# Rework of the closing stage: last down-projection columns, final norm and store split across engines, plus earlier loads of the last compression weights and two small schedule moves

A Trainium2 kernel in raw Bass, reviewed for correctness before it was run.

## The reference

~~~python
import jax, jax.numpy as jnp
from jax import lax
import numpy as np
D_MODEL = 1024
BATCH = 1
SEQ = 1024
DEPTH = 1
CONV_CH = D_MODEL // 2
CONV_K = 3
N_HEADS = 8
HEAD_DIM = (D_MODEL // 2) // N_HEADS
N_KV_HEADS = 2
GQA = N_HEADS // N_KV_HEADS
N_BRANCH = 3
CMP_BLOCK = 32
CMP_STRIDE = 16
CMP_HIDDEN = 256
SEL_BLOCK = 64
SEL_TOP = 16
WINDOW = 512
Q_BLOCK = 128
D_FF = ((8 * D_MODEL // 3 + 255) // 256) * 256
NORM_EPS = 1e-6
kernel_name = "hymba_conv_nsa_alibi_block"
def _proj_sizes():
    kv = N_KV_HEADS * HEAD_DIM
    return [CONV_CH, CONV_CH, CONV_CH, N_HEADS * HEAD_DIM, kv, kv, kv, kv, kv, kv, N_HEADS * N_BRANCH]
def _split_points():
    return [int(v) for v in np.cumsum(_proj_sizes())[:-1]]
def _rmsnorm(x, g):
    xf = x.astype(jnp.float32)
    y = xf * lax.rsqrt(jnp.mean(xf * xf, axis=-1, keepdims=True) + NORM_EPS)
    return (y * g.astype(jnp.float32)).astype(x.dtype)
def _masked_softmax(s, mask):
    s = jnp.where(mask, s, -jnp.inf)
    m = jnp.max(s, axis=-1, keepdims=True)
    m = jnp.where(jnp.isfinite(m), m, 0.0)
    e = jnp.where(mask, jnp.exp(s - m), 0.0)
    return e / jnp.maximum(jnp.sum(e, axis=-1, keepdims=True), 1e-30)
def _alibi_slopes():
    h = jnp.arange(1, N_HEADS + 1, dtype=jnp.float32)
    return jnp.exp2(-8.0 * h / N_HEADS)
def _short_conv(b_gate, c_gate, h, conv_w):
    u = c_gate * h
    up = jnp.pad(u, ((0, 0), (CONV_K - 1, 0), (0, 0)))
    S = u.shape[1]
    conv = sum(conv_w[i] * up[:, i:i + S] for i in range(CONV_K))
    return b_gate * conv
def _compress(k, pos, w1, w2):
    B, S = k.shape[:2]
    nc = (S - CMP_BLOCK) // CMP_STRIDE + 1
    idx = CMP_STRIDE * jnp.arange(nc)[:, None] + jnp.arange(CMP_BLOCK)[None, :]
    blk = k[:, idx] + pos[None, None, :, None, :]
    blk = blk.transpose(0, 1, 3, 2, 4).reshape(B, nc, N_KV_HEADS, CMP_BLOCK * HEAD_DIM)
    return jax.nn.gelu(blk @ w1) @ w2
def _nsa(q, k_cmp, v_cmp, k_sel, v_sel, k_win, v_win, gates,
         k_cmp_pos, k_cmp_w1, k_cmp_w2, v_cmp_pos, v_cmp_w1, v_cmp_w2):
    B, S = q.shape[:2]
    f32 = jnp.float32
    scale = HEAD_DIM ** -0.5
    slopes = _alibi_slopes().reshape(N_KV_HEADS, GQA)[None, :, :, None, None]
    kc = _compress(k_cmp, k_cmp_pos, k_cmp_w1, k_cmp_w2)
    vc = _compress(v_cmp, v_cmp_pos, v_cmp_w1, v_cmp_w2)
    nc = kc.shape[1]
    c_start = CMP_STRIDE * jnp.arange(nc)
    c_end = c_start + CMP_BLOCK - 1
    n_sel = S // SEL_BLOCK
    n_top = min(SEL_TOP, n_sel)
    s_start = SEL_BLOCK * jnp.arange(n_sel)
    ov = jnp.minimum(c_end[:, None] + 1, s_start[None, :] + SEL_BLOCK) - jnp.maximum(c_start[:, None], s_start[None, :])
    overlap = jnp.clip(ov, 0).astype(f32) / CMP_BLOCK
    ks_blk = k_sel.reshape(B, n_sel, SEL_BLOCK, N_KV_HEADS, HEAD_DIM).transpose(0, 3, 1, 2, 4)
    vs_blk = v_sel.reshape(B, n_sel, SEL_BLOCK, N_KV_HEADS, HEAD_DIM).transpose(0, 3, 1, 2, 4)
    bi = jnp.arange(B)[:, None, None, None]
    ki = jnp.arange(N_KV_HEADS)[None, :, None, None]
    kw_pad = jnp.pad(k_win, ((0, 0), (WINDOW, 0), (0, 0), (0, 0)))
    vw_pad = jnp.pad(v_win, ((0, 0), (WINDOW, 0), (0, 0), (0, 0)))
    nq = S // Q_BLOCK
    qb = q.reshape(B, nq, Q_BLOCK, N_KV_HEADS, GQA, HEAD_DIM).transpose(1, 0, 2, 3, 4, 5)
    gb = gates.reshape(B, nq, Q_BLOCK, N_KV_HEADS, GQA, N_BRANCH).transpose(1, 0, 2, 3, 4, 5)
    starts = jnp.arange(nq, dtype=jnp.int32) * Q_BLOCK
    def block(args):
        qi, gi, q0 = args
        t = q0 + jnp.arange(Q_BLOCK, dtype=jnp.int32)
        dist_c = (t[:, None] - c_end[None, :]).astype(f32)
        s_c = jnp.einsum('bqkgd,bnkd->bkgqn', qi, kc).astype(f32) * scale - slopes * dist_c
        p_c = _masked_softmax(s_c, dist_c >= 0)
        o_c = jnp.einsum('bkgqn,bnkd->bqkgd', p_c.astype(vc.dtype), vc)
        imp = jnp.einsum('bkgqn,nj->bkqj', p_c, overlap)
        jblk = jnp.arange(n_sel)[None, :]
        imp = jnp.where(s_start[None, :] > t[:, None], -jnp.inf, imp)
        forced = (jblk == 0) | (jblk == (t[:, None] // SEL_BLOCK))
        imp = jnp.where(forced, jnp.inf, imp)
        _, idx = lax.top_k(imp, n_top)
        k_g = ks_blk[bi, ki, idx].reshape(B, N_KV_HEADS, Q_BLOCK, n_top * SEL_BLOCK, HEAD_DIM)
        v_g = vs_blk[bi, ki, idx].reshape(B, N_KV_HEADS, Q_BLOCK, n_top * SEL_BLOCK, HEAD_DIM)
        pos = (idx[..., None] * SEL_BLOCK + jnp.arange(SEL_BLOCK)).reshape(B, N_KV_HEADS, Q_BLOCK, n_top * SEL_BLOCK)
        dist_s = (t[None, None, :, None] - pos).astype(f32)[:, :, None]
        s_s = jnp.einsum('bqkgd,bkqmd->bkgqm', qi, k_g).astype(f32) * scale - slopes * dist_s
        p_s = _masked_softmax(s_s, dist_s >= 0)
        o_s = jnp.einsum('bkgqm,bkqmd->bqkgd', p_s.astype(v_g.dtype), v_g)
        kwi = lax.dynamic_slice_in_dim(kw_pad, q0, Q_BLOCK + WINDOW, axis=1)
        vwi = lax.dynamic_slice_in_dim(vw_pad, q0, Q_BLOCK + WINDOW, axis=1)
        kpos = q0 - WINDOW + jnp.arange(Q_BLOCK + WINDOW, dtype=jnp.int32)
        dist_w = t[:, None] - kpos[None, :]
        mask_w = (dist_w >= 0) & (dist_w < WINDOW) & (kpos[None, :] >= 0)
        s_w = jnp.einsum('bqkgd,bskd->bkgqs', qi, kwi).astype(f32) * scale - slopes * dist_w.astype(f32)
        p_w = _masked_softmax(s_w, mask_w)
        o_w = jnp.einsum('bkgqs,bskd->bqkgd', p_w.astype(vwi.dtype), vwi)
        return gi[..., 0:1] * o_c + gi[..., 1:2] * o_s + gi[..., 2:3] * o_w
    out = lax.map(block, (qb, gb, starts))
    return out.transpose(1, 0, 2, 3, 4, 5).reshape(B, S, N_HEADS * HEAD_DIM)
def setup_inputs(seed: int = 0) -> dict:
    key = jax.random.key(seed)
    ks = jax.random.split(key, 20)
    nrm = jax.random.normal
    d_in = sum(_proj_sizes())
    f = jnp.float32
    return {
        "x": nrm(ks[0], (BATCH, SEQ, D_MODEL), f),
        "norm1_g": 1.0 + 0.1 * nrm(ks[1], (DEPTH, D_MODEL), f),
        "w_in": nrm(ks[2], (DEPTH, D_MODEL, d_in), f) * D_MODEL ** -0.5,
        "conv_w": nrm(ks[3], (DEPTH, CONV_K, CONV_CH), f) * CONV_K ** -0.5,
        "k_cmp_pos": 0.1 * nrm(ks[4], (DEPTH, CMP_BLOCK, HEAD_DIM), f),
        "k_cmp_w1": nrm(ks[5], (DEPTH, CMP_BLOCK * HEAD_DIM, CMP_HIDDEN), f) * (CMP_BLOCK * HEAD_DIM) ** -0.5,
        "k_cmp_w2": nrm(ks[6], (DEPTH, CMP_HIDDEN, HEAD_DIM), f) * CMP_HIDDEN ** -0.5,
        "v_cmp_pos": 0.1 * nrm(ks[7], (DEPTH, CMP_BLOCK, HEAD_DIM), f),
        "v_cmp_w1": nrm(ks[8], (DEPTH, CMP_BLOCK * HEAD_DIM, CMP_HIDDEN), f) * (CMP_BLOCK * HEAD_DIM) ** -0.5,
        "v_cmp_w2": nrm(ks[9], (DEPTH, CMP_HIDDEN, HEAD_DIM), f) * CMP_HIDDEN ** -0.5,
        "gn_conv_g": 1.0 + 0.1 * nrm(ks[10], (DEPTH, CONV_CH), f),
        "gn_nsa_g": 1.0 + 0.1 * nrm(ks[11], (DEPTH, N_HEADS * HEAD_DIM), f),
        "w_out": nrm(ks[12], (DEPTH, CONV_CH + N_HEADS * HEAD_DIM, D_MODEL), f) * (CONV_CH + N_HEADS * HEAD_DIM) ** -0.5,
        "norm2_g": 1.0 + 0.1 * nrm(ks[13], (DEPTH, D_MODEL), f),
        "w_gate": nrm(ks[14], (DEPTH, D_MODEL, D_FF), f) * D_MODEL ** -0.5,
        "w_up": nrm(ks[15], (DEPTH, D_MODEL, D_FF), f) * D_MODEL ** -0.5,
        "w_down": nrm(ks[16], (DEPTH, D_FF, D_MODEL), f) * D_FF ** -0.5,
        "norm_f_g": 1.0 + 0.1 * nrm(ks[17], (D_MODEL,), f),
    }
def reference(x, norm1_g, w_in, conv_w, k_cmp_pos, k_cmp_w1, k_cmp_w2, v_cmp_pos, v_cmp_w1, v_cmp_w2,
              gn_conv_g, gn_nsa_g, w_out, norm2_g, w_gate, w_up, w_down, norm_f_g):
    h = x
    B, S, _ = x.shape
    for l in range(DEPTH):
        u = _rmsnorm(h, norm1_g[l])
        proj = u @ w_in[l]
        cb, cc, ch, q, kc, vc, ksl, vsl, kw, vw, g = jnp.split(proj, _split_points(), axis=-1)
        conv_out = _short_conv(cb, cc, ch, conv_w[l])
        kvs = lambda t_: t_.reshape(B, S, N_KV_HEADS, HEAD_DIM)
        qh = q.reshape(B, S, N_KV_HEADS, GQA, HEAD_DIM)
        gates = jax.nn.sigmoid(g.reshape(B, S, N_KV_HEADS, GQA, N_BRANCH))
        nsa_out = _nsa(qh, kvs(kc), kvs(vc), kvs(ksl), kvs(vsl), kvs(kw), kvs(vw), gates,
                       k_cmp_pos[l], k_cmp_w1[l], k_cmp_w2[l], v_cmp_pos[l], v_cmp_w1[l], v_cmp_w2[l])
        mixed = jnp.concatenate([_rmsnorm(conv_out, gn_conv_g[l]), _rmsnorm(nsa_out, gn_nsa_g[l])], axis=-1)
        h = h + mixed @ w_out[l]
        u2 = _rmsnorm(h, norm2_g[l])
        h = h + (jax.nn.silu(u2 @ w_gate[l]) * (u2 @ w_up[l])) @ w_down[l]
    return _rmsnorm(h, norm_f_g)
_drawn_inputs = setup_inputs
def setup_inputs(seed=0):
    import zlib
    import numpy as np
    out = dict(_drawn_inputs(seed))
    spreads = {}
    factors = {'k_cmp_pos': 8.0}
    for name, (base, spread) in spreads.items():
        noise = np.random.default_rng([zlib.crc32(name.encode()), seed]).standard_normal(out[name].shape)
        drawn = base * np.exp(spread * noise) if base else spread * noise
        out[name] = __import__('jax').numpy.asarray(drawn.astype(out[name].dtype))
    for name, factor in factors.items():
        out[name] = (out[name] * factor).astype(out[name].dtype)
    return out
~~~

## The kernel before

This version passed the check below.

Parts that the change does not touch are left out, as marked.

~~~python
from contextlib import ExitStack
import concourse.bass as bass
from concourse import mybir
P = 128
SEQ, DM = 1024, 1024
NT = SEQ // P
KD = DM // P
HALVES, HT = 2, NT // 2
HN = HT * P
CONV = 512
CT = CONV // P
NH, HD, NKV, GQA = 8, 64, 2, 4
CMP_BLOCK, CMP_STRIDE, CMP_HID = 32, 16, 256
NC = (SEQ - CMP_BLOCK) // CMP_STRIDE + 1
NB = NKV * NC
LP = CMP_BLOCK // 2
SEL_BLOCK, SEL_TOP = 64, 16
assert SEQ // SEL_BLOCK <= SEL_TOP
WIN_T = 4
WINDOW = WIN_T * P
DFF = 2816
FT = DFF // P
EPS = 1e-6
NBR = 3
NGATE = NH * NBR
D_IN = 3 * CONV + NH * HD + 6 * NKV * HD + NGATE
Q0 = 3 * CONV
KC0, VC0, KS0, VS0, KW0, VW0 = (Q0 + NH * HD + P * n for n in range(6))
QT = NH * HD // P
FIRST_COLS = [Q0 + P * t for t in range(QT)] + [KS0, KW0, VS0, VW0, KC0, VC0]
N_FIRST = len(FIRST_COLS)
N_IN = N_FIRST + 3 * CT + 1
GATE0 = P - NGATE
ACT_EV = N_FIRST + CT + 1
DVE_EV = N_FIRST + 2 * CT
PIECES = [(0, 8), (8, 8), (16, FT - 16)]
NPC = len(PIECES)
CMP_PC = 4
CMP_PE = {(0, 0): N_FIRST + 3, (0, 1): N_FIRST + 4, (0, 2): N_FIRST + 7, (0, 3): N_FIRST + 8,
          (1, 0): N_IN - 3, (1, 1): N_IN - 2, (1, 2): N_IN - 1, (1, 3): N_IN - 1}
CMP_SP = {N_FIRST: [0], N_FIRST + 1: [1], N_FIRST + 6: [2], N_FIRST + 7: [3], N_FIRST + 10: [4],
          N_FIRST + 11: [5], N_IN - 1: [6, 7]}
W_BACK = HALVES * N_IN
N_OUT = HALVES * KD
N_FFN = 2 * FT + NPC * KD
W_END = W_BACK + N_OUT + HALVES * N_FFN
MASKED = -1.0e38
CMP, SEL, WIN = range(NBR)
FLOOR = -1.0e30
SLOTS = 8
UNITS = NT * NKV
SLOT_COLS = SEQ + WINDOW + P + HD
# ... lines 53 to 58 left out
KTS = [key_tiles(u // NKV) for u in range(UNITS)]
KT_BASE = [sum(len(k) for k in KTS[:u]) for u in range(UNITS + 1)]
ITEMS = 2 * GQA
N_ITEMS = ITEMS * UNITS
BEATS = ITEMS + 1
N_KT = KT_BASE[UNITS]
LAG = 2
GROUP_END = [KT_BASE[u] + max(q for q, (b, _, _) in enumerate(KTS[u]) if b == br)
             for u in range(UNITS) for br in range(NBR)]
GROUP_START = [0] + [e + 1 for e in GROUP_END[:-1]]
# ... lines 69 to 80 left out
def hymba_block(nc, x, norm1_g, w_in, conv_w, k_cmp_pos, k_cmp_w1, k_cmp_w2, v_cmp_pos, v_cmp_w1,
                v_cmp_w2, gn_conv_g, gn_nsa_g, w_out, norm2_g, w_gate, w_up, w_down, norm_f_g, out):
    f32, f32r = mybir.dt.float32, mybir.dt.float32r
    ALU = mybir.AluOpType
    ACT = mybir.ActivationFunctionType
# ... lines 86 to 99 left out
    with ctx:
# ... lines 101 to 108 left out
        def sem(name):
            return ctx.enter_context(nc.semaphore(name))
        place = [0]
        def small(name, shape, dt=f32):
            size = 4
            for n in shape[1:]:
                size *= n
            t = at(name, place[0], shape, dt)
            place[0] += (size + 31) // 32 * 32
            assert place[0] <= 8 * KiB, place[0]
            return t
        ident = small("ident", [P, P])
        fold = small("fold", [P, HD])
        ones = small("ones", [P, P])
        ssq = small("ssq", [P, NT])
        rms = small("rms", [P, NT])
        inv = small("inv", [P, NT])
        gconv = small("gconv", [P, CT])
        taps = small("taps", [P, 3, CT])
        gates = small("gates", [P, NT, NGATE])
        carry = small("carry", [P, CT, 2])
        pos = small("pos", [P, 2, LP])
        w2d = small("w2d", [P, 2, 2, 2 * HD])
        qscale = small("qscale", [P, QT])
        kcc = small("kcc", [P, 2, NKV, NC + 1], f32r)
        vcc = small("vcc", [P, NKV, 2 * HD], f32r)
        nmax = small("nmax", [P, SLOTS, NBR])
        rsum = small("rsum", [P, SLOTS, NBR])
        rsafe = small("rsafe", [P, SLOTS, NBR])
        rinv = small("rinv", [P, SLOTS, NBR])
        wgt = small("wgt", [P, SLOTS, NBR])
        convT = at("convT", 8 * KiB, [P, CT, SEQ])
        wraw = at("wraw", 104 * KiB, [P, 2, 1024])
# ... lines 142 to 196 left out
        psum = ctx.enter_context(nc.psum_tensor("psum", [P, 8, 512], f32))
# ... lines 198 to 258 left out
        s_ms = sem("s_ms")
        s_n = sem("s_n")
        cm_hi = sem("cm_hi")
        cm_lo = sem("cm_lo")
        y_sb = sem("y_sb")
        y_tr = sem("y_tr")
        y_add = sem("y_add")
        sil = sem("sil")
        glu = sem("glu")
        g_hi = sem("g_hi")
        g_lo = sem("g_lo")
        fin = sem("fin")
        stored = sem("stored")
        block = ctx.enter_context(nc.Block())
        def raw(ap):
            return ap.bitcast(f32)
        def slot(w):
            return w % 2
        def w_of(hf, stage):
            return W_BACK + {"out": KD * hf, "glu": N_OUT + N_FFN * hf, "down": N_OUT + N_FFN * hf + 2 * FT}[stage]
        @block.sync
        def _(sp):
            def load_w(w, par, src, cols=1024):
                sp.wait_ge(w_lo, w - 1)
                sp.dma_start(wraw[:, par, 0:cols].rearrange("p (k m) -> p k m", m=src.shape[2]), src)\
                    .then_inc(w_in_sem[par], 16)
            def cols_of(k):
                if k < N_FIRST:
                    return FIRST_COLS[k]
                if k == N_IN - 1:
                    return D_IN - P
                c, n = divmod(k - N_FIRST, 3)
                return P * c + (CONV, 2 * CONV, 0)[n]
            def store(hf):
                for t in range(HT):
                    sp.wait_ge(fin, HT * hf + t + 1)
                    sp.dma_start(out_t[:, HT * hf + t, :], res[hf][:, t, :]).then_inc(stored, 16)
            for t in range(HT):
                sp.dma_start(xin[0][:, t, :], x_t[:, t, :]).then_inc(x_in[t], 16)
                if t == 0:
                    sp.dma_start(g1b[:, :], norm1_g[0].partition_broadcast(P)).then_inc(g1_in, 16)
            for w in range(2):
                sp.dma_start(wraw[:, w, :].rearrange("p (k m) -> p k m", m=P),
                             w_in_k[:, :, cols_of(w):cols_of(w) + P]).then_inc(w_in_sem[w], 16)
            sp.dma_start(xin[1][:, :, :], x_t[:, HT:NT, :]).then_inc(x_in[HT], 16)
            with nc.allow_non_contiguous_dma(reason="small parameters, once"):
                sp.dma_start(gconv[:, :], gn_conv_g[0].rearrange("(c p) -> p c", p=P)).then_inc(vecs, 16)
                for n in range(3):
# ... lines 307 to 311 left out
            def stage_out(hf, k):
# ... lines 313 to 320 left out
                elif k in (8, 9):
# ... lines 322 to 324 left out
                    for g in range(NKV):
# ... lines 326 to 328 left out
                        sp.dma_start(kcs[HD:P, n, g, tok - 1 + skip:tok - 1 + HN], src[:, skip:HN])\
                            .then_inc(kc_out[n], 16)
            def stack_k(hf, brs):
                cols = slice(HN * hf, HN * (hf + 1))
                for br in brs:
                    for g in range(NKV):
                        for d in range(2):
                            sp.dma_start(raw(ks[HD * d:HD * (d + 1), br, :, g, cols]),
                                         raw(kT[HD * g:HD * (g + 1), br, :, cols])).then_inc(ks_out[hf], 16)
            def load_w1(j):
                n, pc = divmod(j, CMP_PC)
                if j >= 2:
# ... lines 341 to 343 left out
            for hf in range(HALVES):
                for k in range(N_IN):
                    w = N_IN * hf + k
                    if w >= 2:
                        load_w(w, slot(w), w_in_k[:, :, cols_of(k):cols_of(k) + P])
                    if k >= 2:
                        stage_out(hf, k - 2)
                    if hf and k in CMP_SP:
                        if k == N_FIRST:
                            sp.wait_ge(x_n, NT)
                            sp.wait_ge(c_ss, CT)
                        for j in CMP_SP[k]:
                            if j < 6:
                                load_w1(j)
            sp.wait_ge(w_used, W_BACK)
            stack_k(0, (0,))
            for j in CMP_SP[N_IN - 1]:
                load_w1(j)
            stack_k(0, (1,))
            stack_k(1, (0, 1))
            def out_tile(m):
                w = W_BACK + m
                c = P * (m % KD)
                load_w(w, slot(w), w_out_k[:, :, c:c + P])
            sp.wait_ge(pt, KT_BASE[UNITS - 1])
            for m in range(2):
                out_tile(m)
            sp.wait_ge(sel_read, UNITS * GQA)
            sp.wait_ge(wc_read, UNITS * GQA)
            sp.dma_start(gnsa[:, :], gn_nsa_g[0].partition_broadcast(P)).then_inc(gn_in, 16)
            sp.dma_start(res[0][:, 0:2, :], x_t[:, 0:2, :]).then_inc(res_in[0], 16)
            for m in range(2, 4):
                out_tile(m)
            sp.wait_ge(o_done, UNITS)
            sp.dma_start(res[0][:, 2:HT, :], x_t[:, 2:HT, :]).then_inc(res_in[0], 16)
            for m in range(4, 4 + HT):
                out_tile(m)
            sp.wait_ge(s_n, NT)
            for t in range(HT):
                out_tile(4 + HT + t)
                sp.dma_start(res[1][:, t, :], x_t[:, HT + t, :]).then_inc(res_in[1], 16)
            sp.wait_ge(cm_lo, HALVES * CT)
            sp.dma_start(g2[:, :], norm2_g[0].partition_broadcast(P)).then_inc(g2_in, 16)
            sp.dma_start(gf[:, :], norm_f_g.partition_broadcast(P)).then_inc(g2_in, 16)
            for m in range(4 + 2 * HT, N_OUT):
                out_tile(m)
# ... lines 390 to 406 left out
        def _(pool):
# ... lines 408 to 412 left out
            pool.memset(fold[:, :], 0.0).then_inc(pool_own, 1)
            pool.memset(ones[:, :], 1.0).then_inc(consts, 1)
            pool.memset(raw(kcc[:, :, :, :]), 0.0).then_inc(consts, 1)
            pool.memset(carry[:, :, :], 0.0).then_inc(consts, 1)
# ... lines 417 to 424 left out
            def distances(step):
# ... lines 426 to 431 left out
                elif step == 1:
                    pool.iota(dwin[:, :], pattern=[[1, WINDOW + P]], base=-WINDOW, channel_multiplier=-1,
                              allow_small_or_imprecise_dtypes=True).then_inc(pool_own, 1)
                    pool.iota(dcmp[:, :, :], pattern=[[-P, NT], [CMP_STRIDE, NC]], base=CMP_BLOCK - 1,
                              channel_multiplier=-1, allow_small_or_imprecise_dtypes=True).then_inc(pool_own, 1)
                elif step == 2:
                    pool.wait_ge(pool_own, 6)
# ... lines 439 to 466 left out
            for u in range(UNITS):
# ... lines 468 to 474 left out
                pool.wait_ge(o_part, NBR * (u + 1))
                pool.tensor_tensor(o, parts[:, u % 2, 2, :], parts[:, u % 2, 0, :], ALU.add).then_inc(pool_own, 1)
                pool.wait_ge(pool_own, 8 + u)
                pool.tensor_tensor(o, o, parts[:, u % 2, 1, :], ALU.add).then_inc(o_done, 1)
            for m in range(2, KD):
                w_lo_of(W_BACK + m, slot(W_BACK + m))
# ... lines 481 to 486 left out
                    w_lo_of(k + (W_BACK + d), slot(W_BACK + d))
            for hf in range(HALVES):
                w0 = w_of(hf, "glu")
                with pool.Fori(0, 2 * FT, 2) as k:
                    for d in range(2):
                        w_lo_of(k + (w0 + d), slot(w0 + d))
                w0 = w_of(hf, "down")
                with pool.Fori(0, KD // 2) as mm:
                    for e in range(2):
                        for n, (_, nk) in enumerate(PIECES):
                            d = NPC * e + n
                            w_lo_of(mm * (2 * NPC) + (w0 + d), slot(w0 + d), nk * P)
        @block.scalar
        def _(act):
            def w_hi_of(w, par, pairs, cols=1024):
                act.wait_ge(w_in_sem[par], pairs * 16)
                act.activation(whi[:, par, 0:cols], wraw[:, par, 0:cols], ACT.Copy).then_inc(w_hi, 1)
            def next_w(w, pairs, cols=1024, par=None):
                act.wait_ge(w_used, w - 1)
                w_hi_of(w, slot(w) if par is None else par, pairs, cols)
            def norm_tile(t):
                act.wait_ge(x_in[t], 16)
                if t:
                    act.wait_ge(x_sq, 2 * t)
                act.activation(junk1[:, :], xin[0][:, t, :], ACT.Square, accum_out=ssq[:, t:t + 1])\
                    .then_inc(x_sq, 1)
                act.wait_ge(x_ms, 2 * t + 1)
                act.activation(rms[:, t:t + 1], ssq[:, t:t + 1], ACT.Sqrt).then_inc(x_sq, 1)
            def norm_hi(n):
                t = n % HT
                for b in range(2):
                    act.wait_ge(tr, 2 * n + b + 1)
                    act.activation(uhi[:, 4 * b:4 * b + 4, P * t:P * (t + 1)],
                                   psum[:, 2 * (n % 2) + b, :].rearrange("p (k m) -> p k m", m=P),
                                   ACT.Copy).then_inc(tr_hi, 1)
            def second_norm(k):
                if k in (1, 2):
                    if k == 1:
                        act.wait_ge(x_in[HT], 16)
                    for t in (2 * k - 2, 2 * k - 1):
                        if t:
                            act.wait_ge(x2_sq, t)
                        act.activation(junk1[:, :], xin[1][:, t, :], ACT.Square,
                                       accum_out=ssq[:, HT + t:HT + t + 1]).then_inc(x2_sq, 1)
                if k == 3:
                    act.wait_ge(x2_ms, 1)
                    act.activation(rms[:, HT:NT], ssq[:, HT:NT], ACT.Sqrt).then_inc(x2_sq, 1)
            def v_hi(hf):
                for br in range(2):
                    act.wait_ge(vt, 3 * hf + br + 1)
                    act.activation(vs[:, br, HT * hf:HT * (hf + 1), :, 0:HD],
                                   psum[:, 6 + br, :].rearrange("p (t g d) -> p t g d", t=HT, g=NKV),
                                   ACT.Copy).then_inc(vt_hi, 1)
            def gate_exp(hf):
                act.wait_ge(vt, 3 * hf + 3)
                act.activation(gates[:, HT * hf:HT * (hf + 1), :],
                               psum[:, 6, :].rearrange("p (t m) -> p t m", m=P)[:, :, GATE0:P],
                               ACT.Exp, scale=-1.0).then_inc(gexp, 1)
            def conv_square(hf, c):
                n = CT * hf + c
# ... lines 547 to 550 left out
            def conv_root(hf):
                act.wait_ge(c_ms, hf + 1)
                act.activation(crms[hf][:, :], crms[hf][:, :], ACT.Sqrt).then_inc(c_rt, 1)
            def evacuate(hf, k):
                w, tok, bank = N_IN * hf + k, HN * hf, 4 + k % 2
                if k < QT:
# ... lines 557 to 560 left out
                    act.activation(qstage[:, k % 2, 0, :], psum[:, bank, :], ACT.Copy,
                                   scale=qscale[:, k:k + 1]).then_inc(act_ev, 1)
                elif k < QT + 2:
                    act.wait_ge(w_used, w + 1)
                    act.activation(kT[:, k - QT, 0, tok:tok + HN], psum[:, bank, :], ACT.Copy).then_inc(act_ev, 1)
                elif k < N_FIRST:
                    act.wait_ge(w_used, w + 1)
                    dst = vraw if k < QT + 4 else kcraw
                    if hf and k >= QT + 4:
                        act.wait_ge(kc_out[k % 2], 64)
                    act.activation(dst[0:HD, k % 2, :], psum[0:HD, bank, :], ACT.Copy).then_inc(act_ev, 1)
                elif k == N_IN - 1:
                    act.wait_ge(w_used, w + 1)
                    act.activation(graw[:, :], psum[:, bank, :], ACT.Copy).then_inc(act_ev, 1)
                elif (k - N_FIRST) % 3 == 0:
                    c = (k - N_FIRST) // 3
                    act.wait_ge(w_used, w + 1)
                    act.wait_ge(dve_ev, DVE_EV * hf + N_FIRST + 2 * c)
                    act.activation(ccs[:, :], psum[:, bank, :], ACT.Copy).then_inc(act_ev, 1)
            def hidden(n):
                act.wait_ge(w1_used, CMP_PC * (n + 1))
                act.activation(hid[0:NB, 0, :], psum[0:NB, n, 0:CMP_HID], ACT.Copy).then_inc(h0, 1)
                act.wait_ge(h1, n + 1)
                act.activation(hid[0:NB, 2, :], hid[0:NB, 1, :], ACT.Tanh, scale=(2 / 3.141592653589793) ** 0.5)\
                    .then_inc(h2, 1)
            def hidden_turned(n):
                act.wait_ge(h4, n + 1)
                act.activation(hidT[:, :, :], psum[:, n, CMP_HID:CMP_HID + 2 * NB].rearrange("p (t m) -> p t m", t=2),
                               ACT.Copy, scale=0.5).then_inc(h5, 1)
            def compressed_hi(n):
                act.wait_ge(m2, n + 1)
                if n == 0:
                    act.activation(kcc[:, 0, :, 0:NC], psum[:, 0, 0:NB].rearrange("p (g m) -> p g m", g=NKV),
                                   ACT.Copy).then_inc(cc_hi, 1)
                else:
                    act.activation(vcc[0:NC, :, 0:HD], psum[0:NC, 1, 0:P].rearrange("p (g d) -> p g d", g=NKV),
                                   ACT.Copy).then_inc(cc_hi, 1)
            act.wait_ge(consts, CONSTS_FIRST)
            act.activation(rms[:, 0:1], ones[:, 0:1], ACT.Sqrt)
            for t in range(HT):
                norm_tile(t)
                if t == 1:
                    act.wait_ge(own, NH)
                if t:
                    norm_hi(t - 1)
                if t == 2:
                    w_hi_of(0, 0, 1)
            norm_hi(HT - 1)
            for hf in range(HALVES):
                for k in range(N_IN):
                    w = N_IN * hf + k
# ... lines 612 to 639 left out
            def exp_item(m):
                n, wc = divmod(m, 2)
                i, s = n // GQA // NKV, slot_of(n)
                n_sel, n_win = P * (i + 1), P * min(i + 1, WIN_T + 1)
                act.wait_ge(wc_read if wc else sel_read, n + 1)
                cols = ((WIN, n_sel, n_win), (CMP, n_sel + n_win, NC)) if wc else ((SEL, 0, n_sel),)
                for br, c0, cn in cols:
# ... lines 647 to 649 left out
            def outputs(g):
                act.wait_ge(pv, GROUP_END[g] + 1)
                act.activation(osb[:, g % 2, :], psum[:, 6 + g % 2, :], ACT.Copy).then_inc(o_sb, 1)
            def hi_tile(kt):
                rows = rows_of(kt)
# ... lines 655 to 659 left out
                for g in groups_ending(kt - LAG):
                    outputs(g)
            def square(k, src, col, junk):
                if k:
                    act.wait_ge(s_sq, k)
                act.activation(junk, src, ACT.Square, accum_out=ssq[:, col:col + 1]).then_inc(s_sq, 1)
            def root(ms, c0, c1):
# ... lines 667 to 718 left out
            for n in range(N_OUT):
# ... lines 720 to 742 left out
                if n in (KD + 2, KD + 3):
                    act.wait_ge(y_add, KD)
                    act.wait_ge(cm_lo, HALVES * CT)
                    for t in (0, 1) if n == KD + 2 else (2, 3):
# ... lines 747 to 752 left out
            for hf in range(HALVES):
                w0, f0 = w_of(hf, "glu"), FT * hf
                def silu_of(f, par):
                    act.activation(silu[:, par, :], psum[:, 2 * par, :], ACT.Silu).then_inc(sil, 1)
                def glu_step(f, par, first):
                    a = w0 + 1
                    act.wait_ge(w_used, f * 2 + (a - 1))
# ... lines 760 to 765 left out
                    if not first:
                        act.wait_ge(glu, f + f0)
                        act.activation(hhi[:, ds(f - 1, 1), :],
                                       silu[:, 1 - par:2 - par, :], ACT.Copy).then_inc(g_hi, 1)
                glu_step(0, 0, True)
                if hf:
                    act.wait_ge(y_add, N_OUT + KD)
                    for t in range(HT):
                        h_square(2, res[0], t)
# ... lines 775 to 783 left out
                act.wait_ge(glu, f0 + FT)
                act.activation(hhi[:, FT - 1, :], silu[:, 1, :], ACT.Copy).then_inc(g_hi, 1)
                w0, y0 = w_of(hf, "down"), N_OUT + KD * hf
                act.wait_ge(g_lo, f0 + FT)
                last_w = w0 + NPC * KD - 1
                with act.Fori(0, KD // 2 - 1) as mm:
                    for e in range(2):
                        for n in range(NPC):
                            d = NPC * e + n + 1
                            nk = PIECES[(n + 1) % NPC][1]
                            act.wait_ge(w_used, mm * (2 * NPC) + (w0 + d - 1))
                            w_hi_of(mm * (2 * NPC) + (w0 + d), slot(w0 + d), mm * NPC + ((w0 + d) // 2 + 1), nk * P)
                        act.wait_ge(w_used, mm * (2 * NPC) + (w0 + NPC * (e + 1)))
                        copy_y(mm * 2 + (y0 + e), e, 4 + e)
                for e in range(2):
                    for n in range(NPC):
                        w = w0 + NPC * (KD - 2 + e) + n + 1
                        if w < W_END:
                            next_w(w, w // 2 + 1, PIECES[(n + 1) % NPC][1] * P if w <= last_w else 1024)
                        if hf == 0 and e == 0:
                            if n < 2:
                                for t in (2 * n, 2 * n + 1):
                                    h_square(1, res[1], t)
                            else:
                                h_root(1)
                    act.wait_ge(w_used, w0 + NPC * (KD - 2 + e + 1))
                    copy_y(y0 + KD - 2 + e, e, 4 + e)
                    if hf == 0:
                        for t in (2 * e, 2 * e + 1):
                            h_hi(1, t)
            act.wait_ge(y_add, N_OUT + 2 * KD)
            for t in range(HT):
                h_square(3, res[1], t)
            h_root(3)
        @block.tensor
        def _(pe):
            def mm3(bank_ap, w_ap_hi, w_ap_lo, x_hi, x_lo, first, last):
                pe.matmul(bank_ap, w_ap_hi, x_hi, start=first, stop=False)
                pe.matmul(bank_ap, w_ap_hi, x_lo, start=False, stop=False)
                return pe.matmul(bank_ap, w_ap_lo, x_hi, start=False, stop=last)
            def dense(par, bank, xh, xl, k0=0, nk=KD, first=True, last=True):
                for k in range(nk):
                    c = slice(P * k, P * (k + 1))
                    ins = mm3(psum[:, bank, :], whi[:, par, c], wlo[:, par, c], xh[:, k0 + k, :], xl[:, k0 + k, :],
                              first and k == 0, last and k == nk - 1)
                return ins
# ... lines 830 to 1057 left out
            def project(n, par, hf):
                pe.wait_ge(w_lo, n + (W_BACK + 1))
                dense(slot(W_BACK + par), 4 + par, mhi[:, hf], mlo[:, hf]).then_inc(w_used, 1)
            def h_turn(hf, t):
                pe.wait_ge(s_n, NT + HT * hf + t + 1)
                for b in range(2):
                    n = tr_h(hf) + 2 * t + b
                    pe.wait_ge(tr_lo, n - 3 if t >= 2 else tr_h(hf))
                    for k in range(4):
                        ins = pe.transpose(psum[:, 2 * (t % 2) + b, P * k:P * (k + 1)],
# ... lines 1068 to 1078 left out
            for n in range(2, KD):
# ... lines 1080 to 1086 left out
                else:
                    pe.wait_ge(y_add, n - 3)
                turn(n - 2, n % 2)
                if n < 2 + HT:
# ... lines 1091 to 1094 left out
            def out_step(n, par):
                pe.wait_ge(y_sb, n - 1)
                project(n, par, 1)
                pe.wait_ge(y_add, n - 3)
                turn(n - 2, par)
            with pe.Fori(KD, N_OUT - 2, 2) as n:
# ... lines 1101 to 1106 left out
            for e in range(2):
                pe.wait_ge(y_add, N_OUT - 3 + e)
                turn(N_OUT - 2 + e, e)
            for hf in range(HALVES):
                pe.wait_ge(tr_hi, tr_h(hf) + 2 * HT)
                pe.wait_ge(tr_lo, tr_h(hf) + 2 * HT)
                w0, f0 = w_of(hf, "glu"), FT * hf
                for f in range(2):
                    for d in range(2):
                        pe.wait_ge(w_lo, w0 + 2 * f + d + 1)
                        dense(slot(w0 + d), 2 * f + d, vhi, vlo).then_inc(w_used, 1)
                with pe.Fori(2, FT, 2) as f:
                    for e in range(2):
                        pe.wait_ge(glu, f + (f0 + e - 1))
                        for d in range(2):
                            pe.wait_ge(w_lo, f * 2 + (w0 + 2 * e + d + 1))
                            dense(slot(w0 + d), 2 * e + d, vhi, vlo).then_inc(w_used, 1)
                w0, y0 = w_of(hf, "down"), N_OUT + KD * hf
                def down(m, e, first=False):
                    pe.wait_ge(y_sb, m + (y0 + e - 1))
                    for n, (k0, nk) in enumerate(PIECES):
                        d = NPC * e + n
                        if first:
                            pe.wait_ge(g_lo, f0 + k0 + nk)
                            pe.wait_ge(g_hi, f0 + k0 + nk)
                        pe.wait_ge(w_lo, m * NPC + (w0 + d + 1))
                        dense(slot(w0 + d), 4 + e, hhi, hlo, k0, nk, n == 0, n == NPC - 1).then_inc(w_used, 1)
                def down_step(m, e):
                    down(m, e)
                    pe.wait_ge(y_add, m + (y0 + e - 3))
                    turn(m + (y0 + e - 2), e)
                for e in range(2):
                    down(0, e, e == 0)
                with pe.Fori(2, KD if hf else KD - 2, 2) as m:
                    for e in range(2):
                        down_step(m, e)
                if hf == 0:
                    for e in range(2):
                        down_step(KD - 2, e)
                        for t in (2 * e, 2 * e + 1):
                            h_turn(1, t)
                for e in range(2):
                    pe.wait_ge(y_add, y0 + KD - 3 + e)
                    turn(y0 + KD - 2 + e, e)
        @block.vector
        def _(dve):
            class Own:
                n = 0
            def did(ins):
                ins.then_inc(own, 1)
                Own.n += 1
            def settle():
                dve.wait_ge(own, Own.n)
            for h in range(NH):
                did(dve.memset(qscale[HD * (h % 2):HD * (h % 2 + 1), h // 2:h // 2 + 1],
                               HD ** -0.5 * 2.0 ** (h + 1)))
            def norm_tile(t):
# ... lines 1164 to 1166 left out
                dve.wait_ge(x_sq, 2 * t + 2)
                dve.reciprocal(inv[:, t:t + 1], rms[:, t:t + 1]).then_inc(x_ms, 1)
                dve.wait_ge(x_ms, 2 * t + 2)
                if t == 0:
                    dve.wait_ge(g1_in, 16)
                norm_x(t)
            def norm_x(n):
                o = xin[n // HT][:, n % HT, :]
                dve.scalar_tensor_tensor(o, o, inv[:, n:n + 1], g1b[:, :], ALU.mult, ALU.mult).then_inc(x_n, 1)
            def norm_lo(n):
                t = n % HT
# ... lines 1178 to 1182 left out
            def second_norm(k):
# ... lines 1184 to 1187 left out
                if k == 4:
                    dve.wait_ge(x2_sq, HT + 1)
                    dve.reciprocal(inv[:, HT:NT], rms[:, HT:NT]).then_inc(x2_ms, 1)
                    dve.wait_ge(x2_ms, 2)
                if 4 <= k < 4 + HT:
# ... lines 1193 to 1370 left out
            def weighed(gr):
# ... lines 1372 to 1377 left out
                dve.tensor_tensor(parts[:, u % 2, br, :].rearrange("p (h d) -> p h d", d=HD),
                                  psum[:, 6 + gr % 2, 0:GQA * HD].rearrange("p (h d) -> p h d", d=HD), w,
                                  ALU.mult).then_inc(o_part, 1)
            def lo_tile(kt):
                rows = rows_of(kt)
# ... lines 1383 to 1385 left out
                for gr in groups_ending(kt - LAG - 1):
                    weighed(gr)
            def mean(c0, c1, width, squares):
                dve.wait_ge(s_sq, squares)
                dve.tensor_scalar(ssq[:, c0:c1], ssq[:, c0:c1], 1.0 / width, EPS, ALU.mult, ALU.add)\
                    .then_inc(s_ms, 1)
            def inverse(steps, c0, c1, roots):
                dve.wait_ge(s_sq, roots)
                dve.reciprocal(inv[:, c0:c1], rms[:, c0:c1]).then_inc(s_ms, 1)
                dve.wait_ge(s_ms, steps)
            def nsa_norm(t):
                if t % HT >= 2:
                    dve.wait_ge(tr, TR_NSA + t - 1)
                dve.scalar_tensor_tensor(nnsa[t // HT][:, t % 2, :], nsa[:, t, :], inv[:, t:t + 1], gnsa[:, :],
                                         ALU.mult, ALU.mult).then_inc(s_n, 1)
            def nsa_lo(t):
                dve.wait_ge(tr_hi, TR_NSA + t + 1)
                c = P * (t % HT)
                dve.tensor_tensor(mlo[:, t // HT, CT:KD, c:c + P],
                                  psum[:, t % 2, :].rearrange("p (k m) -> p k m", m=P),
                                  raw(mhi[:, t // HT, CT:KD, c:c + P]), ALU.subtract).then_inc(tr_lo, 1)
            def beside_last(b):
                if b == 0:
                    inverse(2, 0, NT - 1, NT)
                    dve.wait_ge(gn_in, 16)
                    dve.wait_ge(qk_wc, UNITS * GQA)
                if 1 <= b < 1 + HT:
                    nsa_norm(b - 1)
                if 3 <= b < 3 + HT:
                    nsa_lo(b - 3)
            dve.wait_ge(consts, CONSTS_ALL)
            for m in range(ITEMS):
                masked(m)
            for u in range(UNITS):
                if u == UNITS - 1:
# ... lines 1421 to 1430 left out
            for kt in range(N_KT - LAG - 1, N_KT):
                for gr in groups_ending(kt):
                    weighed(gr)
            def h_mean(k):
                c0 = HT * (k % 2)
                mean(c0, c0 + HT, DM, sq_base(k) + HT)
            def h_inverse(k):
                c0 = HT * (k % 2)
                inverse(ms_base(k) + 2, c0, c0 + HT, sq_base(k) + HT + 1)
            def h_norm(hf, t):
                if t >= 2:
                    dve.wait_ge(tr, tr_h(hf) + 2 * (t - 1))
                c = HT * hf + t
                dve.scalar_tensor_tensor(nrm[:, t % 2, :], res[hf][:, t, :], inv[:, c:c + 1], g2[:, :],
                                         ALU.mult, ALU.mult).then_inc(s_n, 1)
            def h_lo(hf, t):
                for b in range(2):
                    dve.wait_ge(tr_hi, tr_h(hf) + 2 * t + b + 1)
# ... lines 1449 to 1451 left out
            def add_y(n, par, dst):
                dve.wait_ge(y_tr, n + 1)
                dve.tensor_tensor(dst, dst, psum[:, 6 + par, :].rearrange("p (t m) -> p t m", t=HT), ALU.add)\
                    .then_inc(y_add, 1)
            def add_col(n):
                c = P * (n % KD)
                hf = n // KD % HALVES
                add_y(n, n % 2, res[hf][:, :, c:c + P])
            def final(hf, t):
                c = HT * hf + t
                dve.scalar_tensor_tensor(res[hf][:, t, :], res[hf][:, t, :], inv[:, c:c + 1], gf[:, :],
                                         ALU.mult, ALU.mult).then_inc(fin, 1)
            mean(NT - 1, NT, NH * HD, NT + 1)
            inverse(4, NT - 1, NT, NT + 2)
# ... lines 1466 to 1498 left out
            for hf in range(HALVES):
# ... lines 1500 to 1507 left out
                                      ALU.subtract).then_inc(g_lo, 1)
                if hf:
                    h_mean(2)
                    glu_of(0, 0)
                    h_inverse(2)
                    for t in range(HT):
                        final(0, t)
                    glu_of(1, 1)
                with dve.Fori(hf, FT // 2) as ff:
                    for e in range(2):
                        glu_of(ff * 2 + e, e)
                y0 = N_OUT + KD * hf
                with dve.Fori(0, KD // 2 if hf else KD // 2 - 2) as mm:
                    for d in range(2):
                        add_y(mm * 2 + (y0 + d), d, res[hf][:, :, ds(mm * (2 * P) + P * d, P)])
                if hf == 0:
                    h_mean(1)
                    h_inverse(1)
                    for t in range(2):
                        h_norm(1, t)
                    for e in range(2):
                        add_col(y0 + KD - 4 + e)
                        for t in (2 * e, 2 * e + 1):
                            h_lo(1, t)
                        if e == 0:
                            for t in range(2, HT):
                                h_norm(1, t)
                    for n in range(y0 + KD - 2, y0 + KD):
                        add_col(n)
            h_mean(3)
            h_inverse(3)
            for t in range(HT):
                final(1, t)
CONSTS_FIRST = 2 + 1 + 2
CONSTS_ALL = CONSTS_FIRST + 3
VECS = 16 * (1 + 3 + 2 * 3)
TR_NSA = 2 * NT
def sq_base(k):
    return NT + 2 + (HT + 1) * k
def ms_base(k):
    return 4 + 2 * k
def tr_h(hf):
    return TR_NSA + NT + 2 * HT * hf
_INS = ["x", "norm1_g", "w_in", "conv_w", "k_cmp_pos", "k_cmp_w1", "k_cmp_w2", "v_cmp_pos", "v_cmp_w1",
        "v_cmp_w2", "gn_conv_g", "gn_nsa_g", "w_out", "norm2_g", "w_gate", "w_up", "w_down", "norm_f_g"]
def kernel(**inputs):
# ... lines 1554 to 1558 left out
    for name in _INS:
        a = np.ascontiguousarray(inputs[name])
        arrays[f"in_{name}"] = a
        args.append(nc.dram_tensor(f"in_{name}", a.shape, mybir.dt.from_np(a.dtype), kind="ExternalInput").ap())
    args.append(nc.dram_tensor("out_h", (1, SEQ, DM), mybir.dt.float32, kind="ExternalOutput").ap())
# ... lines 1564 to 1567 left out
~~~

## The change

The change shortens the tail. The tensor engine transposes two finished output columns between weight pieces of the last down-projection column, so the scalar engine can square the first 896 columns of the second half before the last 128 arrive. The two partial sums are then added, and the final scaling of the last token tile is shared between the scalar engine and Pool while the vector engine does the other three. In addition the last two compression weight pieces are loaded inside the projection loop, the NSA inverse moves one beat later, and the square-root warm-up writes a column of its own.

~~~diff
--- before.py
+++ after.py
@@ -125,8 +125,9 @@
         inv = small("inv", [P, NT])
         gconv = small("gconv", [P, CT])
         taps = small("taps", [P, 3, CT])
         gates = small("gates", [P, NT, NGATE])
+        spare = small("spare", [P, 1])
         carry = small("carry", [P, CT, 2])
         pos = small("pos", [P, 2, LP])
         w2d = small("w2d", [P, 2, 2, 2 * HD])
         qscale = small("qscale", [P, QT])
@@ -267,8 +268,10 @@
         glu = sem("glu")
         g_hi = sem("g_hi")
         g_lo = sem("g_lo")
         fin = sem("fin")
+        scaled = sem("scaled")
+        fin_last = sem("fin_last")
         stored = sem("stored")
         block = ctx.enter_context(nc.Block())
         def raw(ap):
             return ap.bitcast(f32)
@@ -290,9 +293,12 @@
                 c, n = divmod(k - N_FIRST, 3)
                 return P * c + (CONV, 2 * CONV, 0)[n]
             def store(hf):
                 for t in range(HT):
-                    sp.wait_ge(fin, HT * hf + t + 1)
+                    if HT * hf + t == NT - 1:
+                        sp.wait_ge(fin_last, 1)
+                    else:
+                        sp.wait_ge(fin, HT * hf + t + 1)
                     sp.dma_start(out_t[:, HT * hf + t, :], res[hf][:, t, :]).then_inc(stored, 16)
             for t in range(HT):
                 sp.dma_start(xin[0][:, t, :], x_t[:, t, :]).then_inc(x_in[t], 16)
                 if t == 0:
@@ -352,15 +358,11 @@
                         if k == N_FIRST:
                             sp.wait_ge(x_n, NT)
                             sp.wait_ge(c_ss, CT)
                         for j in CMP_SP[k]:
-                            if j < 6:
-                                load_w1(j)
+                            load_w1(j)
             sp.wait_ge(w_used, W_BACK)
-            stack_k(0, (0,))
-            for j in CMP_SP[N_IN - 1]:
-                load_w1(j)
-            stack_k(0, (1,))
+            stack_k(0, (0, 1))
             stack_k(1, (0, 1))
             def out_tile(m):
                 w = W_BACK + m
                 c = P * (m % KD)
@@ -495,8 +497,10 @@
                     for e in range(2):
                         for n, (_, nk) in enumerate(PIECES):
                             d = NPC * e + n
                             w_lo_of(mm * (2 * NPC) + (w0 + d), slot(w0 + d), nk * P)
+            pool.wait_ge(scaled, 1)
+            pool.tensor_tensor(res[1][:, HT - 1, :], res[1][:, HT - 1, :], gf[:, :], ALU.mult).then_inc(fin_last, 1)
         @block.scalar
         def _(act):
             def w_hi_of(w, par, pairs, cols=1024):
                 act.wait_ge(w_in_sem[par], pairs * 16)
@@ -595,9 +599,9 @@
                 else:
                     act.activation(vcc[0:NC, :, 0:HD], psum[0:NC, 1, 0:P].rearrange("p (g d) -> p g d", g=NKV),
                                    ACT.Copy).then_inc(cc_hi, 1)
             act.wait_ge(consts, CONSTS_FIRST)
-            act.activation(rms[:, 0:1], ones[:, 0:1], ACT.Sqrt)
+            act.activation(spare[:, :], ones[:, 0:1], ACT.Sqrt)
             for t in range(HT):
                 norm_tile(t)
                 if t == 1:
                     act.wait_ge(own, NH)
@@ -799,8 +803,15 @@
                     for n in range(NPC):
                         w = w0 + NPC * (KD - 2 + e) + n + 1
                         if w < W_END:
                             next_w(w, w // 2 + 1, PIECES[(n + 1) % NPC][1] * P if w <= last_w else 1024)
+                        if hf and e == 1:
+                            if n == 0:
+                                act.activation(spare[:, :], ones[:, 0:1], ACT.Sqrt)
+                            if n == 1:
+                                act.wait_ge(y_add, y0 + KD - 1)
+                                for t in range(HT):
+                                    square(sq_base(3) + t, res[1][:, t, 0:DM - P], HT + t, nrm[:, 1, 0:DM - P])
                         if hf == 0 and e == 0:
                             if n < 2:
                                 for t in (2 * n, 2 * n + 1):
                                     h_square(1, res[1], t)
@@ -812,10 +823,15 @@
                         for t in (2 * e, 2 * e + 1):
                             h_hi(1, t)
             act.wait_ge(y_add, N_OUT + 2 * KD)
             for t in range(HT):
-                h_square(3, res[1], t)
-            h_root(3)
+                act.wait_ge(s_sq, sq_base(3) + HT + t)
+                act.activation(nrm[:, 1, 0:P], res[1][:, t, DM - P:DM], ACT.Square,
+                               accum_out=rms[:, HT + t:HT + t + 1]).then_inc(s_sq, 1)
+            root(ms_base(3) + 1, HT, NT)
+            act.wait_ge(s_ms, ms_base(3) + 2)
+            act.activation(res[1][:, HT - 1, :], res[1][:, HT - 1, :], ACT.Copy, scale=inv[:, NT - 1:NT])\
+                .then_inc(scaled, 1)
         @block.tensor
         def _(pe):
             def mm3(bank_ap, w_ap_hi, w_ap_lo, x_hi, x_lo, first, last):
                 pe.matmul(bank_ap, w_ap_hi, x_hi, start=first, stop=False)
@@ -1121,12 +1137,16 @@
                         for d in range(2):
                             pe.wait_ge(w_lo, f * 2 + (w0 + 2 * e + d + 1))
                             dense(slot(w0 + d), 2 * e + d, vhi, vlo).then_inc(w_used, 1)
                 w0, y0 = w_of(hf, "down"), N_OUT + KD * hf
-                def down(m, e, first=False):
+                def down(m, e, first=False, last=False):
                     pe.wait_ge(y_sb, m + (y0 + e - 1))
                     for n, (k0, nk) in enumerate(PIECES):
                         d = NPC * e + n
+                        if last and n == 1:
+                            for y in range(y0 + KD - 3, y0 + KD - 1):
+                                pe.wait_ge(y_add, y - 1)
+                                turn(y, y % 2)
                         if first:
                             pe.wait_ge(g_lo, f0 + k0 + nk)
                             pe.wait_ge(g_hi, f0 + k0 + nk)
                         pe.wait_ge(w_lo, m * NPC + (w0 + d + 1))
@@ -1136,19 +1156,19 @@
                     pe.wait_ge(y_add, m + (y0 + e - 3))
                     turn(m + (y0 + e - 2), e)
                 for e in range(2):
                     down(0, e, e == 0)
-                with pe.Fori(2, KD if hf else KD - 2, 2) as m:
+                with pe.Fori(2, KD - 2, 2) as m:
                     for e in range(2):
                         down_step(m, e)
-                if hf == 0:
-                    for e in range(2):
-                        down_step(KD - 2, e)
-                        for t in (2 * e, 2 * e + 1):
-                            h_turn(1, t)
-                for e in range(2):
-                    pe.wait_ge(y_add, y0 + KD - 3 + e)
-                    turn(y0 + KD - 2 + e, e)
+                down_step(KD - 2, 0)
+                for t in range(2) if hf == 0 else ():
+                    h_turn(1, t)
+                down(KD - 2, 1, last=True)
+                for t in range(2, HT) if hf == 0 else ():
+                    h_turn(1, t)
+                pe.wait_ge(y_add, y0 + KD - 2)
+                turn(y0 + KD - 1, 1)
         @block.vector
         def _(dve):
             class Own:
                 n = 0
@@ -1404,9 +1424,9 @@
                 dve.tensor_tensor(mlo[:, t // HT, CT:KD, c:c + P],
                                   psum[:, t % 2, :].rearrange("p (k m) -> p k m", m=P),
                                   raw(mhi[:, t // HT, CT:KD, c:c + P]), ALU.subtract).then_inc(tr_lo, 1)
             def beside_last(b):
-                if b == 0:
+                if b == 1:
                     inverse(2, 0, NT - 1, NT)
                     dve.wait_ge(gn_in, 16)
                     dve.wait_ge(qk_wc, UNITS * GQA)
                 if 1 <= b < 1 + HT:
@@ -1516,28 +1536,34 @@
                 with dve.Fori(hf, FT // 2) as ff:
                     for e in range(2):
                         glu_of(ff * 2 + e, e)
                 y0 = N_OUT + KD * hf
-                with dve.Fori(0, KD // 2 if hf else KD // 2 - 2) as mm:
+                with dve.Fori(0, KD // 2 - 2) as mm:
                     for d in range(2):
                         add_y(mm * 2 + (y0 + d), d, res[hf][:, :, ds(mm * (2 * P) + P * d, P)])
                 if hf == 0:
                     h_mean(1)
                     h_inverse(1)
                     for t in range(2):
                         h_norm(1, t)
-                    for e in range(2):
-                        add_col(y0 + KD - 4 + e)
-                        for t in (2 * e, 2 * e + 1):
-                            h_lo(1, t)
-                        if e == 0:
-                            for t in range(2, HT):
-                                h_norm(1, t)
-                    for n in range(y0 + KD - 2, y0 + KD):
+                    add_col(y0 + KD - 4)
+                    for t in range(2):
+                        h_lo(1, t)
+                        h_norm(1, t + 2)
+                    for n in range(y0 + KD - 3, y0 + KD - 1):
                         add_col(n)
-            h_mean(3)
-            h_inverse(3)
-            for t in range(HT):
+                    for t in range(2, HT):
+                        h_lo(1, t)
+                    add_col(y0 + KD - 1)
+                else:
+                    for n in range(y0 + KD - 4, y0 + KD):
+                        add_col(n)
+            dve.wait_ge(s_sq, sq_base(3) + 2 * HT)
+            did(dve.tensor_tensor(ssq[:, HT:NT], ssq[:, HT:NT], rms[:, HT:NT], ALU.add))
+            settle()
+            mean(HT, NT, DM, sq_base(3) + 2 * HT)
+            inverse(ms_base(3) + 2, HT, NT, sq_base(3) + 2 * HT + 1)
+            for t in range(HT - 1):
                 final(1, t)
 CONSTS_FIRST = 2 + 1 + 2
 CONSTS_ALL = CONSTS_FIRST + 3
 VECS = 16 * (1 + 3 + 2 * 3)
~~~

## The check

The check is the build for the chip, then a run in the instruction-level simulator with its race detector on. The run must end, and the outputs must be finite and agree with the reference within bounds. The ways it can end:

A. it passes
B. a data race: two accesses to the same memory (SBUF, PSUM or DRAM) that nothing orders, a PSUM bank conflict among them
C. a semaphore race: a wait that different increments can meet, or an increment or clear that is not ordered with a wait and can change what the wait sees
D. deadlock or hang: instructions wait on each other for ever, whether the build finds the cycle, the simulator stops, or the run times out
E. NaN or inf turns up in an output or on the way
F. wrong values: finite, but they differ from the reference by more than the check allows
G. a read of memory that was never written or still holds another tile's data, or an access out of bounds
H. the build refuses the kernel: no space, an operand or instruction that the hardware rules do not allow, or a check of the builder such as low-precision accumulation
I. the chip stops the program with an error

## The review, before the run

**Transposes inside the last column (riskiest).** The rule is that `turn(n)` needs `y_add` ≥ n−1, because bank 6+n%2 last held n−2.
- `Fori(2, KD - 2, 2)` turns y0..y0+3 and `down_step(KD - 2, 0)` turns y0+4. The block under `if last and n == 1` turns y0+5 and y0+6 after `pe.wait_ge(y_add, y - 1)`. The closing `turn(y0 + KD - 1, 1)` waits for y0+6. That is eight turns, each with the right bound and parity.
- Bank 5's accumulation group stays open across these transposes. They write banks 7 and 6, and `has_written` is cleared per bank (the Trainium skill, "PSUM — Partial Sum Buffer"), so the sum survives.

**Cycle check, hf = 1.**
- In the e == 1, n == 1 step ACT calls `next_w` for w0+23 first. That needs `w_used` ≥ w0+22, which is PE's piece 0 and comes before PE's inner turns. Only then does ACT wait for `y_add` ≥ 31.
- `y_add` = 31 needs turn(30), which needs `copy_y(y0+6)`. ACT issued that at the end of e == 0.
- PE's last two pieces have their split weights already, so `copy_y(y0+7)` follows. No cycle.

**Cycle check, hf = 0 (y0 = 16).**
- DVE runs h_norm 0 and 1, add 20, h_lo 0, h_norm 2, h_lo 1, h_norm 3, adds 21 and 22, h_lo 2 and 3, add 23.
- PE runs turn 20, h_turn 0 and 1, piece 0, turns 21 and 22, the other pieces, h_turn 2 and 3, turn 23.
- Turn 22 needs add 20, which precedes h_lo 0. h_lo 2 needs `h_hi(1, 2)`, which follows `copy_y(23)`; that copy needs turn 21 and the last pieces. `h_turn(1, 2)` needs h_norm 2 and h_lo 0, both earlier. Every wait points backwards.

**Add counts.** `Fori(0, KD // 2 - 2)` gives four adds and the explicit `add_col` calls give four more, in both halves. In `add_col`, n = 28..31 selects res[1], columns 4..7.

**Square and mean counts.**
- `sq_base(3)` = 25. Four partial squares reach 29, four tail squares reach 33, the root reaches 34. DVE waits for 33 and then 34.
- `ms_base(3)` = 10. The mean gives 11, for which `root` waits; the reciprocal gives 12, for which ACT's scale waits.
- DVE reads `rms` in `ssq += rms` and `settle()`s before the mean. ACT overwrites `rms` only after s_ms 11.

**Concurrent access to res[1].** ACT reads columns 0:896 while DVE adds into 896:1024. The bytes are disjoint. The older `uhi` traffic already interleaves strided blocks between engines, so strided overlap of ranges alone should not be flagged.

**Junk buffer.** `nrm[:, 1]` was last read by `h_turn(1, 3)`, and ACT has waited for `tr` since then. It was already live beside `hhi`, `whi` and the y staging during the first half, so aliasing is unlikely.

**Last tile.**
- The order is ACT scale, `scaled`, Pool multiply, `fin_last`, store.
- Pool has no visible direct wait for `gf`. DVE must have taken that DMA before `final(0, t)`; its s_ms 12 leads to ACT and then to `scaled`, so the order is transitive.
- `fin` reaches 4 + 3 = 7, which matches the waits left in `store`.

**SP move.** Pieces 6 and 7 now rely on `load_w1`'s own `j >= 2` wait, as pieces 2 to 5 already did. PE uses pieces 4 and 5 at N_IN−3 and N_IN−2. At that point SP owes the projections no further weight load, so no deadlock is visible.

**`beside_last`.** At b == 1 the inverse still precedes `nsa_norm(0)` in the same call.

**`spare`.** The listed small tensors end at byte 7040 of 8192. The two writes are on ACT, far apart, with many cross-engine waits between them. The warm-up wrote `rms` the same way before.

**Numerics.** 896 + 128 columns are summed before dividing by DM. Scale and then gain equals the fused form. Copy with a per-partition scale is already used with `qscale`.

**Least trusted.** First, the hidden wait in `load_w1` for pieces 6 and 7, which no longer have `w_used` ≥ W_BACK in front of them. Second, `Own.n`, which would be too low if a hidden `did` sat inside a Fori.

A 88%, B 5%, C 1%, D 2.5%, E 0.5%, F 1%, G 1%, H 0.8%, I 0.2%.

Forecast: A.

## The result

The version passed the check.

## Which parts matter

Each of these was run through the same check:

- the change without its part at lines 294 to 362 (from `sp.wait_ge(fin, HT * hf + t + 1)`) of the kernel before: deadlocked ("DeadlockException: Deadlock detected! / simulate(): machine quiescent with 5 timeline(s) still parked — deadlock: /   core 0 I-562: parked on SemWait { wait: SyncWait { sync_type: semaphore, id: 182, ant_name: Some("fin"), wait_mode: sem_ge_imm, wait_value: Some(8), wait_reg: None }, receive_overhead_ns: 0 }")
- the change without its part at lines 499 to 803 (from `@block.scalar`) of the kernel before: deadlocked ("DeadlockException: Deadlock detected! / simulate(): machine quiescent with 17 timeline(s) still parked — deadlock: /   core 0 I-2631: parked on DeviceAcquire { device: Engine { engine: Activation, component: WAIT_STAGE }, role: OTHER, parts: DeviceParts { mask: 65535, mode: 0 } }")

## Why

**The last store (decided by a run).** The vector engine now ends with `for t in range(HT - 1):` around `final(1, t)`. `fin` therefore gets 4 increments in the first half and 3 in the second, and stops at 7.

The last token tile goes from ACT's Copy with `.then_inc(scaled, 1)`, to `pool.wait_ge(scaled, 1)` and the Pool multiply, to `fin_last`, to `sp.wait_ge(fin_last, 1)`. Without the part at lines 294 to 362, SP keeps `sp.wait_ge(fin, HT * hf + t + 1)`, which asks for 8 on its last tile. The tool names exactly this wait: "fin" with wait value 8. It is not a cycle: the vector engine's last `final` has already run and nothing else adds to `fin`.

**The split sum of squares (a run agrees).** `sq_base(3)` is 25. The four partial squares of columns 0 to 895 bring `s_sq` to 29, the four tail squares to 33 and the root to 34. ACT's tail loop starts with a wait for `sq_base(3) + HT + t`, so for 29.

Leaving out lines 499 to 803 removes the partial squares and Pool's multiply while that tail stays. In code order ACT then stops at its tail wait for 29 with `s_sq` at 25, ahead of its root and its scale. DVE stops at `dve.wait_ge(s_sq, sq_base(3) + 2 * HT)`, and SP's wait on `fin_last`, which lies behind its waits for `fin`, has no increment left. The message shows an instruction queued for the Activation wait stage. That fits, but it names no semaphore.

The two sums live in `ssq` and `rms`. DVE adds them, calls `settle()`, and only then increments `s_ms` to 11, for which `root` waits before it overwrites `rms`.

**When the early squares may start.** `act.wait_ge(y_add, y0 + KD - 1)` asks for 31. That covers the additions 24 to 30, which are the seven column blocks in `0:DM - P`. Asking for 32 would be a cycle: addition 31 needs the last transpose, that needs ACT's `copy_y` of 31, and ACT issues that copy after this wait. Asking for 30 would let ACT read columns that DVE is still updating. Neither slip was run.

**Transposes inside an open accumulation.** `turn(y, y % 2)` runs for y0+5 and y0+6 between piece 0 and piece 1 of the last column. The column accumulates in bank 5; the transposes go to the banks that `add_y` reads, 6 and 7. A flag that starts a group clears written-bits only in its own 2 KiB bank (the Trainium skill, "PSUM — Partial Sum Buffer"), so piece 1 still adds to piece 0. Sending a transpose to bank 5 would have lost the partial sum (not run).

The guard `pe.wait_ge(y_add, y - 1)` means that addition y-2 has emptied the bank. The turns stay in order, as `dve.wait_ge(y_tr, n + 1)` needs.

**First-half order.** Turn 22 waits for `y_add` 21, and DVE issues addition 20 before `h_lo(1, 0)`. `h_turn(1, 2)` needs `h_norm(1, 2)`, which DVE now issues right after `h_lo(1, 0)`. All of these waits point backwards.

**Not settled.** Both left-out runs remove several edits at once, so the earlier loading of pieces 6 and 7 and the `spare` column were not tested alone, and the `beside_last` move is in neither. The reordering on the tensor and vector engines was not left out either; it stands on the pass of the whole and the counts above.

## On a chip

By the Trainium skill's "SBUF — State Buffer" page, Pool's two-input multiply, which reads SBUF, and the vector engine's `final`, which has two SBUF inputs, can block each other on the shared port. That would cost time but not correctness, because the semaphores order the data. Whether the early Sqrt on `spare` and the three-engine ending save time on a chip rests on nothing shown.

## The review in hindsight

The forecast was right. The deciding steps were the counts: "`fin` reaches 4 + 3 = 7, which matches the waits left in `store`" and "Four partial squares reach 29, four tail squares reach 33, the root reaches 34". The first left-out run stops on `fin` at 8, and the second fits ACT's wait for 29.

The cycle check of the last column was also sound, since it placed ACT's wait for 31 after the split of w0+23 and before `copy_y(y0+7)`.

One step is loose. "PE's last two pieces have their split weights already" holds for ACT's high halves only; `dense` also reads `wlo`, which Pool writes after ACT's increment. The conclusion stands, because Pool's loop does not need anything ACT does later. "Aliasing is unlikely" for `nrm` was a judgement, not a closed check.

## What to carry to other kernels

When part of a loop's work moves to another engine, recount every semaphore the old loop raised: the first left-out run stopped because a wait for 8 outlived a counter that now ends at 7. When one reduction is split into two passes that count on one semaphore, the second pass's wait values depend on the first, so check both together. Before transposes are slipped into an open matmul accumulation, check that they write other PSUM banks, since the written-bits are cleared per bank and quadrant, and that a wait shows the last reader of each target bank has finished.
